# A change to a kernel

A Trainium2 kernel in raw Bass. Each change is traced through the code before it is run; then its result is given, and at the end why.

## The inputs

From the reference program:

~~~python
D_MODEL = 1024
BATCH = 1
SEQ = 512
DEPTH = 1
N_META = 16
BLOCK = 128
WINDOW = 128
HEAD_DIM = 64
A_HEADS = D_MODEL // 256
A_V_DIM = 2 * HEAD_DIM
A_WIDTH = A_HEADS * A_V_DIM
B_HEADS = D_MODEL // 128
B_KV_HEADS = max(1, B_HEADS // 4)
B_GROUP = B_HEADS // B_KV_HEADS
B_WIDTH = B_HEADS * HEAD_DIM
D_FF = -(-8 * D_MODEL // (3 * 256)) * 256
EPS = 1e-6
QA_W = A_HEADS * 2 * HEAD_DIM
KA_W = A_HEADS * 2 * HEAD_DIM
VA_W = A_WIDTH
QB_W = B_WIDTH
KB_W = B_KV_HEADS * HEAD_DIM
VB_W = B_KV_HEADS * HEAD_DIM
GATE_W = D_MODEL
PROJ_W = QA_W + KA_W + VA_W + QB_W + KB_W + VB_W + 2 * GATE_W
DEPTH_2 = 2
N_A_LAYERS = (DEPTH_2 + 1) // 2
N_C_LAYERS = DEPTH_2 // 2
D_FF_2 = 4 * D_MODEL
NEG = -1e30
CONV_WIDTH = D_MODEL // 2
CONV_GROUPS = 8
CONV_K = 3
MLA_HEADS = 8
MLA_NOPE = 64
MLA_ROPE = 32
MLA_V = 64
MLA_KV_RANK = 256
MLA_Q_RANK = 3 * MLA_KV_RANK
ROPE_THETA = 10000.0
MLA_Q_BLOCK = 128
A_IN = 3 * CONV_WIDTH + MLA_Q_RANK + MLA_KV_RANK + MLA_ROPE
NSA_HEADS = 16
def setup_inputs(seed=0):
    out = dict(first_inputs(seed))
    for name, value in second_inputs(seed + 1).items():
        if name != "x":
            out[name + "_2"] = value
    return out
def setup_inputs(seed=0):
    import zlib
    import numpy as np
    out = dict(_drawn_inputs(seed))
    spreads = {}
    factors = {'subln_gain': 3.862,
     'sink_logits': 8.0,
     'a_q_norm_2': 8.0,
     'a_kv_norm_2': 4.289,
     'c_cmp_pe_k_2': 8.0}
    for name, (base, spread) in spreads.items():
        noise = np.random.default_rng([zlib.crc32(name.encode()), seed]).standard_normal(out[name].shape)
        drawn = base * np.exp(spread * noise) if base else spread * noise
        out[name] = __import__('jax').numpy.asarray(drawn.astype(out[name].dtype))
    for name, factor in factors.items():
        out[name] = (out[name] * factor).astype(out[name].dtype)
    return out
~~~

## The kernel

This version passes the check below. Parts that the changes do not touch are left out, as marked.

~~~python
from collections import defaultdict
from contextlib import ExitStack
import numpy as np
import concourse.bass as bass
from concourse import mybir
from concourse.alu_op_type import AluOpType as ALU
ACT = mybir.ActivationFunctionType
AX = mybir.AxisListType
F32 = mybir.dt.float32
F16 = mybir.dt.float16
BF16 = mybir.dt.bfloat16
P = 128
T = 512
NQ = T // P
M = 16
TM = T + M
D = 1024
KD = D // P
HD = 64
# ... lines 20 to 26 left out
NCMP = 31
NCP = 32
# ... lines 29 to 31 left out
TPU = 8
UW = TPU * P
RAW = 6
WR = 8
LOOK = 6
LEAD = 4
# ... lines 38 to 43 stand in the diff
    def tile(self, j, k):
        if self.name in LEADS and j < LEAD:
            return self.tau0 + k * LEAD + j
        return self.tau0 + (j * self.k + k if self.kind == "T" else k * self.width)
class Plan:
    def __init__(self):
        self.st, self.order = {}, []
# ... lines 51 to 58 stand in the diff
            if kind == "T":
                if name in LEADS:
                    for kk in range(k):
                        for j in range(LEAD):
                            self.step(self.tau, 1, kk == k - 1)
# ... lines 64 to 66 left out
            else:
                for t in range(n):
                    for kk in range(k):
                        tau = self.tau + kk * width
# ... lines 71 to 82 left out
        self.n_units = -(-self.tau // TPU)
        self.bank, self.before = [], []
        turn, last = 0, {}
        for s in self.order:
            for j in range(s.n):
                if s.name in SIX:
# ... lines 89 to 94 stand in the diff
                self.before.append(last.get(b, -1))
                self.bank.append(b)
# ... lines 97 to 112 left out
    def step(self, tau, width, last):
# ... lines 114 to 117 left out
        if last:
            self.out_ms.append(self.ms)
            self.out_tau.append(tau)
            self.o += 1
        if ends:
# ... lines 123 to 130 stand in the diff
       ("cv", "T", 12, KD, 1), ("ckv", "T", 2, KD, 1), ("kr", "T", 1, KD, 1), ("cq", "T", 6, KD, 1),
# ... lines 132 to 139 stand in the diff
       ("ckv", 2), ("cq", 6), ("kr", 1), ("kn", 4), ("qr", 2), ("qn", 4), ("ymla", 4), ("p1", 8), ("h0", KFF2), ("p2", 8), ("z", 4), ("pe", 1),
       ("ks", 2), ("kw", 2), ("hid", 2), ("q2", 8), ("ynsa", 8), ("p3", 8), ("h1", KFF2)]
# ... lines 142 to 149 left out
PL = Plan()
# ... lines 151 to 173 left out
        self.kind, self.j, self.half, self.b = kind, j, half, b
# ... lines 175 to 180 left out
        self.n_units = len(self.keys) + self.extra
# ... lines 182 to 185 left out
        self.slots, self.pre, self.ahead = [], [], ahead
        self.values, self.todo = [], defaultdict(list)
        self.branches = kinds[0].branches
        self.c0, self.u0 = c, u
# ... lines 190 to 234 left out
        return t if t is not None and t.kind.name in ("diff", "win") else None
# ... lines 236 to 273 left out
RUNS = make_runs()
# ... lines 275 to 282 left out
N_YC = 8
KC0 = 96
KCW = KC0 + P
KM0 = 32
# ... lines 287 to 317 left out
    half = 16
# ... lines 319 to 328 left out
        for half in range(2):
# ... lines 330 to 345 left out
        for half in range(2):
# ... lines 347 to 356 left out
        for kb in range(NQ):
# ... lines 358 to 363 left out
    for kb in range(NQ):
# ... lines 365 to 391 left out
def build_program(nc, x_in, stream, consts, params, aux, out):
    ctx = ExitStack()
    with ctx:
        def sb(name, shape, dt=F32):
            return ctx.enter_context(nc.sbuf_tensor(name, shape, dt))
        def sem(name):
            return ctx.enter_context(nc.semaphore(name))
# ... lines 399 to 401 left out
        X = sb("X", [P, KD, TM])
        xx = sb("xx", [P, KD, 2, TM], F16)
        xx32 = xx[:, :, :, :].rearrange("p a b c -> p (a b c)").bitcast(F32).rearrange("p (a b) -> p a b", a=KD)
        xa = [xx[:, :, 0, :], xx[:, :, 1, :]]
        sq = sb("sq", [P, 2, TM])
        acc = sb("acc", [P, TM])
        rs = sb("rs", [P, TM])
        rn = sb("rn", [P, NQ + 1])
# ... lines 410 to 426 left out
        nlam = sb("nlam", [P, 1])
# ... lines 428 to 464 left out
        vd, at = view(at, [2, NQ, T])
        vmd, at = view(at, [4, P])
# ... lines 467 to 471 left out
        k1w, at = view(at, [2, T], F16)
# ... lines 473 to 475 left out
        vw, at = view(at, [NQ, 3 * HD])
        vmw, at = view(at, [P])
        ya4, _ = view(qd0, [4, 2, T], F16)
        yb4, _ = view(qw0, [4, 2, T], F16)
        ya_, yb_ = ([a[:, :, x, :] for x in range(2)] for a in (ya4, yb4))
# ... lines 481 to 499 left out
        vz, at = view(0, [NQ, 2, 6 * HD])
# ... lines 501 to 555 left out
                q = {"diff": q2d, "win": q2w, "nsa": q2h}[t.kind.name][:, t.tile, :]
# ... lines 557 to 563 left out
        pT = ctx.enter_context(nc.psum_tensor("pT", [P, 2, 512], F32))
        pO = ctx.enter_context(nc.psum_tensor("pO", [P, 2, 512], F32))
# ... lines 566 to 574 left out
        mm_done = sem("mm_done")
        evicted = sem("evicted")
# ... lines 577 to 587 left out
        dve_chain = sem("dve_chain")
# ... lines 589 to 627 left out
        S = PL.st
# ... lines 629 to 631 left out
        def out_bank(o):
            b = PL.bank[o]
            return pS[:, b, :] if b < 4 else (pT, pO)[b - 4][:, 0, :]
# ... lines 635 to 697 left out
        def _(pe):
            unit = [-1]
            def weights(tau, n=1):
                u = tau // TPU
                if u != unit[0]:
                    pe.wait_ge(lo_split, u + 1)
                    unit[0] = u
                a = (tau % TPU) * P
                return w_hi[:, u % WR, a:a + n * P], w_lo[:, u % WR, a:a + n * P]
            def bank_free(o):
                if PL.before[o] >= 0:
                    pe.wait_ge(evicted, PL.before[o] + 1)
            def out_T(s, j, rhs, n_cols=T, meta=None, rhs_wait=None, inside=None):
                o = s.o0 + j
                bank_free(o)
                ps = out_bank(o)[:, 0:n_cols]
                for k in range(s.k):
                    if inside is not None and k == s.k - 4:
                        inside()
                    if rhs_wait is not None:
                        pe.wait_ge(rhs_ready, rhs_wait + k + 1)
                    tau = s.tile(j, k)
                    wh, wl = weights(tau)
                    ah, al = rhs(0, k), rhs(1, k)
                    f, l = k == 0, k == s.k - 1
                    if meta is not None:
                        mps, mr = meta
                        pe.matmul(mps, wh, mr(0, k), start=f, stop=False)
                        pe.matmul(mps, wh, mr(1, k), start=False, stop=False)
                        pe.matmul(mps, wl, mr(0, k), start=False, stop=l)
                    pe.matmul(ps, wh, ah, start=f, stop=False)
                    pe.matmul(ps, wh, al, start=False, stop=False)
                    mm = pe.matmul(ps, wl, ah, start=False, stop=l)
# ... lines 731 to 754 stand in the diff
            def lead(s, name, then):
                r = PL.r[name]
                for k in range(s.k):
                    pe.wait_ge(rhs_hi, r + k + 1)
                    for j in range(LEAD):
# ... lines 760 to 762 left out
                        wh, wl = weights(s.tile(j, k))
# ... lines 764 to 767 left out
                    for j in range(LEAD):
                        tau = s.tile(j, k)
                        wh, wl = weights(tau)
                        mm = pe.matmul(out_bank(s.o0 + j), wh, xa[1][:, k, 0:T], start=False, stop=k == s.k - 1)
                        if (tau, 0) in PL.marks:
                            mm.then_inc(mm_done, 1)
# ... lines 774 to 783 left out
            def norm_sum(name, meta=False):
# ... lines 785 to 789 left out
                mm.then_inc(norm_mm, 1)
            def norm_spread(name, meta=False):
# ... lines 792 to 794 left out
                pe.matmul(pT[:, 1, :], ones[:, :], diag[:, 0:T], start=True, stop=True).then_inc(norm_wide, 1)
# ... lines 796 to 803 left out
            def direct_norm(name):
# ... lines 805 to 816 left out
                mm.then_inc(norm_wide, 1)
# ... lines 818 to 825 left out
            def extra_scores(kind, n, c):
                ring_free("nat", c)
                ps = nat_bank(c)
                for tile in range(2 * KINDS[kind].tiles):
                    for qi in (range(NQ) if kind != "nsa" else (n,)):
                        if kind == "nsa":
                            at, w, k0 = tile * NCP, NCP, KC0
                        else:
                            at, w, k0 = (tile * NQ + qi) * M, M, KM0
# ... lines 835 to 837 left out
                        mm = pe.matmul(ps[:, at:at + w], q2[:, qs], k2[:, k0:k0 + w], start=False, stop=True)
                mm.then_inc(nat_scored, 1)
            def nat_scores(t, i):
# ... lines 841 to 845 left out
                for qi, c0, k0, n in t.nat[i]:
# ... lines 847 to 850 left out
                    if t.kind.name == "win":
                        b0 = P - qi * P + k0
                        mm = pe.matmul(ps[:, c0:c0 + n], sident[:, 4 * t.half + t.j, :], near[:, b0:b0 + n], start=False, stop=True)
                    elif t.kind.name == "diff":
                        mm = pe.matmul(ps[:, d:d + P], sident[:, 2 * t.j + 1, :], near[:, P:2 * P], start=False, stop=True)
                    else:
                        mm = pe.matmul(ps[:, d:d + P], identb[:, :], causal[:, :], start=False, stop=True)
# ... lines 858 to 865 stand in the diff
                if i == len(t.keys):
                    k0, w = (KC0, NCP) if t.kind.name == "nsa" else (KM0, KM0)
                    for half in range(2):
                        blk = 2 * (t.j % 2) + half if t.kind.name == "nsa" else half
                        at = k0 - w * blk
                        for x, (q, k) in enumerate(extra_passes(t.kind.name, 2 * t.j + half)):
                            mm = pe.matmul(ps, k[:, at:at + P], q, start=half == 0 and x == 0, stop=half == 1 and x == 1)
                    mm.then_inc(key_scored, 1)
                    return
                for kb, c0, q0, n in t.keys[i]:
# ... lines 876 to 879 left out
                    if t.kind.name == "win":
                        b0 = P - kb * P + q0
                        mm = pe.matmul(ps[:, c0:c0 + n], sident[:, 4 * t.half + t.j, :], near[:, b0:b0 + n], start=False, stop=True)
                    elif t.kind.name == "diff":
                        mm = pe.matmul(ps[:, d:d + P], sident[:, 2 * t.j + 1, :], near[:, P:2 * P], start=False, stop=True)
                    else:
                        mm = pe.matmul(ps[:, d:d + P], causal[:, :], identb[:, :], start=False, stop=True)
                mm.then_inc(key_scored, 1)
            def unit_values(us):
# ... lines 889 to 900 left out
                for n_, (kb, c0, q0, n) in enumerate(t.keys[i]):
                    for u in us:
# ... lines 903 to 905 left out
                        mm = pe.matmul(o[rows, q0:q0 + n], values(t, kb), tmp[:, u % 4, c0:c0 + n], start=new, stop=False,
                                       skip_group_check=t.paired)
                        if n_ == len(t.keys[i]) - 1:
                            mm.then_inc(unit_av, 1)
            def turn_lse(t):
# ... lines 911 to 913 left out
                    e = (t.tile - 1 + (8 if t.kind.name == "win" else 0)) // 2 - 1
# ... lines 915 to 917 left out
                for qi in range(NQ):
                    mm = pe.transpose(t16[:, qi * P:(qi + 1) * P], lse_cols[:, qi, :], identh[:, :])
                mm.then_inc(lse_turned, 1)
# ... lines 921 to 929 stand in the diff
                    if t is not None and t.first:
                        pe.wait_ge(lse_rows, t.lse + 1 + t.paired)
                    elif t is not None and not t.paired:
                        pe.wait_ge(lse_rows, t.lse + 1)
                    e = run.ended(s - 2)
                    if e is not None and e.kind.name == "diff":
                        if run.turned(s - 1):
                            pe.wait_ge(lse_rows, run.turned(s - 1).lse + 1)
                        sum_squares(e.j)
                    for i in range(run.steps(s)):
                        now = run.unit(s, i)
                        if now:
                            key_scores(*now)
                        if i == 1 and run.turned(s):
# ... lines 944 to 949 stand in the diff
                    unit_values(us)
            xm = lambda q, k: xa[q][:, k, T:TM]
            full = lambda q, k: xa[q][:, k, :]
            pe.wait_ge(basics_ready, 1)
            lead(S["qa"], "x0", "qb")
            for j in range(2, 4):
                out_T(S["qb"], j, xr)
# ... lines 957 to 972 stand in the diff
                if n == 0:
                    pe.wait_ge(rhs_ready, PL.r["mrg"])
                out_T(S[f"mrg_a{n}"], 0, of(ya_))
                out_T(S[f"mrg_b{n}"], 0, of(yb_))
            for j in range(KD):
                out_T(S["wo"], j, of(mg), rhs_wait=None if j else PL.r["mrg"])
# ... lines 979 to 981 left out
            for j in range(KD):
                out_T(S["ffd"], j, of(ffh), rhs_wait=None if j else PL.r["ff"],
# ... lines 984 to 994 left out
            def rope(n, o):
                pe.wait_ge(evicted, o + 1)
# ... lines 997 to 1010 left out
            out_T(S["qr"], 0, of(cqs), rhs_wait=PL.r["cq"])
# ... lines 1012 to 1019 left out
            pe.wait_ge(evicted, S["qn"].o0 + 1)
# ... lines 1021 to 1025 left out
            def mlp(lay, p_in, h, m):
# ... lines 1027 to 1029 left out
                for j in range(KD):
                    out_T(S[f"dn{lay}"], j, of(ffh), rhs_wait=None if j else PL.r[h],
# ... lines 1032 to 1038 left out
            for c, name in enumerate(("ck1", "cv1")):
# ... lines 1040 to 1043 left out
                for k in range(CL):
                    tau = s.tile(0, k)
                    wh, wl = weights(tau)
# ... lines 1047 to 1052 left out
                    pe.matmul(ps, wh, rh, start=f, stop=False)
                    pe.matmul(ps, wh, rl, start=False, stop=False)
                    mm = pe.matmul(ps, wl, rh, start=False, stop=l)
                    if (tau, 0) in PL.marks:
# ... lines 1057 to 1063 stand in the diff
            pe.wait_ge(rhs_ready, PL.r["hid"] + 2)
            wh, wl = weights(s.tau0)
            for a in range(2):
                ps = out_bank(s.o0)[0:NCMP, a * P:(a + 1) * P]
                hh, hl = (hid[q][:, 1, a * NCMP:(a + 1) * NCMP] for q in range(2))
                pe.matmul(ps, hh, wh, start=True, stop=False)
                pe.matmul(ps, hl, wh, start=False, stop=False)
# ... lines 1071 to 1080 stand in the diff
            direct_norm("mc")
            mlp(1, "p3", "h1", "md")
        @block.scalar
        def _(act):
            n_hi = [0]
            stop = [S["mrg_ga0"].tau0]
            def split_hi(tau_last, look=LOOK + 1, most=WR):
                need, most = tau_last // TPU + 1, n_hi[0] + most
                while n_hi[0] < min(max(need, min(need + look, stop[0] // TPU)), max(need, most)):
                    u = n_hi[0]
                    act.wait_ge(raw_loaded[u % RAW], 16 * (u // RAW + 1))
                    if u >= WR:
                        act.wait_ge(mm_done, PL.unit_ms[u - WR])
                    act.activation(w_hi[:, u % WR, :], w_raw[:, u % RAW, :], ACT.Copy, scale=WS).then_inc(hi_split, 1)
                    n_hi[0] += 1
            def out_of(s, j=0):
                split_hi(PL.out_tau[s.o0 + j], most=splits(s, j))
            def hi(r, dst, a, scale=1.0):
                act.activation(dst, a, ACT.Identity, scale=scale).then_inc(rhs_hi, 1)
            def hi_parts(name, dst):
                for n, (a, j) in enumerate(dst):
                    out_of(S[name], n)
                    act.wait_ge(evicted, S[name].o0 + n + 1)
# ... lines 1104 to 1108 left out
            def norm_copy(name, after_mm=True, meta=False, to=None):
# ... lines 1110 to 1114 left out
                act.activation(to[:, 0:T], pT[:, 1, :], ACT.Copy, scale=f).then_inc(rs_ready, 1)
            def head_parts(name, j, dst):
                out_of(S[name], j)
                act.wait_ge(evicted, S[name].o0 + j + 1)
                for half in range(2):
                    rows = head_rows(half)
                    ins = act.activation(dst(half)[rows], src[rows, j % 2, :], ACT.Identity)
                ins.then_inc(rhs_hi, 1)
# ... lines 1123 to 1148 left out
                act.wait_ge(lse_in, t.tile + 1 + (8 if t.kind.name == "win" else 0))
# ... lines 1150 to 1152 left out
                    act.wait_ge(lse_sum, t.tile + 1 + (8 if t.kind.name == "win" else 0))
# ... lines 1154 to 1156 left out
                    if t.kind.name == "nsa" and t.tile == 0:
# ... lines 1158 to 1183 left out
            def attention(run, dst, look_tau, stop_tau):
                stop[0] = stop_tau
                for n, (kind, _, c) in enumerate(run.pre):
                    extra_exp(kind, c, n)
                    if kind == "win":
                        act.wait_ge(sink_in, 1)
                        act.activation(sink_m[:, :, :], sink_m[:, :, :], ACT.Exp).then_inc(sink_exp, 1)
                pending = None
                for s in range(-run.ahead, run.n):
                    t, nxt = run.at(s), run.at(s + run.ahead)
                    for i in range(run.steps(s)):
                        if run.unit(s, i):
                            key_exp(*run.unit(s, i))
                        if pending is not None:
                            nat_exp(pending)
                            pending = None
                        if nxt is not None and i < len(nxt.nat):
                            pending = nxt.c + i
                        e = run.ended(s - 2)
                        if i == 0 and e is not None and e.kind.name == "diff":
                            y_power(e)
                        if i == 0 and run.summed(s):
                            log_sums(run.summed(s))
                        if i == 1 and run.joined(s):
                            exp_joined(run.joined(s))
                        e = run.ended(s - 1)
                        if i == 2 and e is not None and e.kind.name == "diff":
                            y_square(e)
                        e = run.ended(s - 3)
                        if i == 0 and e is not None and e.kind.name == "diff":
                            y_scaled_hi(e, dst["diff"])
                        e = run.ended(s - 1)
                        if i == 2 and e is not None and e.kind.name != "diff":
                            y_hi(e, dst[e.kind.name])
                    if s >= run.n - WR:
                        split_hi(look_tau, most=1)
                y_hi(run.slots[-1], dst[run.slots[-1].kind.name])
# ... lines 1221 to 1232 left out
            for j in range(4):
                head_parts("qa", j, lambda half: q1d[:, 2 * j + half, :])
            for j in range(4):
# ... lines 1236 to 1244 stand in the diff
            attention(RUNS["mix"], {"diff": ya_, "win": yb_}, S["mrg_ga0"].tau0, S["awo"].tau0)
            for n in range(KD):
                for c, name in enumerate(("ga", "gb")):
                    s = S[f"mrg_{name}{n}"]
                    out_of(s)
                    act.wait_ge(evicted, s.o0 + 1)
# ... lines 1251 to 1255 left out
            for n in range(KD):
                out_of(S["wo"], n)
                act.wait_ge(evicted, S["wo"].o0 + n + 1)
# ... lines 1259 to 1261 left out
            for n in range(KFF1):
                out_of(S["ffgu"], 2 * n)
                act.wait_ge(evicted, S["ffgu"].o0 + 2 * n + 1)
# ... lines 1265 to 1268 left out
            for n in range(KD):
                out_of(S["ffd"], n)
                act.wait_ge(evicted, S["ffd"].o0 + n + 1)
# ... lines 1272 to 1311 left out
            def post_norm(s, m, g_in=None, p_name=None):
                for n in range(KD - 1):
                    out_of(s, n)
                    act.wait_ge(evicted, s.o0 + n + 1)
# ... lines 1316 to 1318 left out
                act.wait_ge(mm_done, PL.out_ms[o])
# ... lines 1320 to 1336 left out
            for j in range(4):
                out_of(S["kvc"], j)
                act.wait_ge(evicted, S["kvc"].o0 + j + 1)
# ... lines 1340 to 1345 left out
            for c, name in enumerate(("ck1", "cv1")):
# ... lines 1347 to 1349 left out
                               scale=0.7978845608028654).then_inc(act_out, 1)
                act.wait_ge(computed, PL.s["hid"] + c + 1)
# ... lines 1352 to 1363 stand in the diff
            act.wait_ge(gate_exp, 1)
            act.activation(gates, gate_t[:, 0, :, :], ACT.Ln, bias=ones[:, 0:1]).then_inc(gate_ln, 1)
            attention(RUNS["nsa"], {"nsa": [x[:, :, 0:T] for x in xa]}, S["cwo"].tau0, PL.n_units * TPU)
            post_norm(S["cwo"], "mc", "g_mpre1", "p3")
# ... lines 1368 to 1370 left out
        def _(dve):
# ... lines 1372 to 1375 left out
            def formed(s, j):
                split_lo(PL.out_tau[s.o0 + j], look=0)
                dve.wait_ge(mm_done, PL.out_ms[s.o0 + j])
            def link(ins):
                chain[0] += 1
                return ins.then_inc(dve_chain, 1)
# ... lines 1382 to 1391 left out
            def out_of(s, j=0):
                o = s.o0 + j
                split_lo(PL.out_tau[o], most=splits(s, j))
                dve.wait_ge(mm_done, PL.out_ms[o])
                return out_bank(o)
# ... lines 1397 to 1451 left out
            def evict_N(s, t, dst, w, rcol):
                ps = out_of(s, t)
                dve.tensor_scalar(dst, ps[:, 0:w], rcol, None, ALU.mult).then_inc(evicted, 1)
# ... lines 1455 to 1477 left out
            def moved(s, j):
                dve.wait_ge(evicted, s.o0 + j + 1)
# ... lines 1480 to 1491 left out
            def head_parts(name, n, hi_, lo_, again=None, f=1.0, r=rs):
                s, r0 = S[name], PL.r[name]
                for j in range(n + 1):
                    if j < n:
                        ps = out_of(s, j)
                        if last_lo[0]:
                            dve.wait_ge(rhs_ready, last_lo[0])
                        dve.scalar_tensor_tensor(out=src[:, j % 2, :], in0=ps, scalar=f, in1=r[:, 0:T], op0=ALU.mult,
                                                 op1=ALU.mult).then_inc(evicted, 1)
                    if j:
                        moved(s, j - 1)
                        head_lo(r0 + j - 1, lambda half: hi_(j - 1, half), lambda half: lo_(j - 1, half),
                                again and (lambda half: again(j - 1, half)), j - 1)
# ... lines 1505 to 1589 left out
            def split_lse(t):
# ... lines 1591 to 1609 left out
                for n, (x, y) in enumerate(((b, a), (a, c), (c, None))):
                    ins = dve.tensor_copy(lse_pieces(t, n), x)
                    if n == 2:
                        ins.then_inc(lse_split, 1)
# ... lines 1614 to 1624 left out
            def y_to_mean(t):
                dve.wait_ge(y_summed, t.j + 1)
                dve.tensor_scalar(sq[:, 0, 0:T], pT[:, 1, :], 1.0 / P, EPS, ALU.mult, ALU.add).then_inc(y_mean, 1)
# ... lines 1628 to 1633 left out
            def y_scale(t):
# ... lines 1635 to 1637 left out
                sync()
                dve.scalar_tensor_tensor(out=r1, in0=y_bank(t.y), scalar=lam[:, 3:4], in1=r0, op0=ALU.mult,
# ... lines 1640 to 1649 stand in the diff
                    dve.wait_ge(gate_ln, 1)
                    link(dve.tensor_tensor(gates, gates, gate_t[:, 1, :, :], ALU.subtract))
                    dve.wait_ge(cbias_t_loaded, 16)
                sync()
                for s in range(-run.ahead, run.n):
                    t, nxt = run.at(s), run.at(s + run.ahead)
                    for i in range(run.steps(s)):
                        e = run.ended(s - 2)
                        if i == 0 and e is not None and e.kind.name == "diff":
                            y_to_mean(e)
                        if i == 2 and run.turned(s):
# ... lines 1661 to 1666 stand in the diff
                        if i == 0 and run.joined(s):
                            join_max(run.joined(s))
                        if i == 2 and run.summed(s):
                            split_lse(run.summed(s))
                        if i == 2 and run.joined(s):
                            join_sum(run.joined(s))
                        e = run.ended(s - 2)
                        if i == 1 and e is not None and e.kind.name == "diff":
                            y_correct(e)
                        if i == 2 and e is not None and e.kind.name == "diff":
                            y_scale(e)
                        e = run.ended(s - 3)
                        if i == 0 and e is not None and e.kind.name == "diff":
                            y_scaled_lo(e, dst["diff"])
                        e = run.ended(s - 1)
                        if i == 2 and e is not None and e.kind.name != "diff":
                            y_lo(e, dst[e.kind.name])
                    if s >= run.n - WR:
                        split_lo(look_tau, most=1)
                y_lo(run.slots[-1], dst[run.slots[-1].kind.name])
# ... lines 1687 to 1729 left out
            mt = tmp[:, 3, :]
            for h in range(4):
                link(dve.tensor_tensor(mt[:, h * M:(h + 1) * M], pO[:, 1, (2 + h) * M:(3 + h) * M], rs[:, T:TM], ALU.mult))
            sync()
# ... lines 1734 to 1748 stand in the diff
            sync()
            for half in range(2):
# ... lines 1751 to 1766 stand in the diff
                for c, name in enumerate(("a", "b")):
                    s = S[f"mrg_{name}{n}"]
                    ps = out_of(s)
                    dve.wait_ge(act_out, 1 + 2 * n + c + 1)
                    dve.scalar_tensor_tensor(out=tmp[:, 2 + c, :], in0=tmp[:, c, :], scalar=1.0, in1=ps, op0=ALU.add,
                                             op1=ALU.mult).then_inc(evicted, 1)
# ... lines 1773 to 1775 left out
            def residual(s, n, f):
                ps = out_of(s, n)
                dve.scalar_tensor_tensor(out=X[:, n, 0:T], in0=ps, scalar=f, in1=X[:, n, 0:T], op0=ALU.mult,
                                         op1=ALU.add).then_inc(evicted, 1)
# ... lines 1780 to 1926 left out
            for c, name in enumerate(("ck1", "cv1")):
# ... lines 1928 to 1930 left out
                dve.tensor_scalar(tmp[:, 0, 0:nc2], ps[:, 0:nc2], 1.0 / WS, cst[:, c:c + 1], ALU.mult,
                                  ALU.add).then_inc(evicted, 1)
# ... lines 1933 to 1941 left out
                dve.scalar_tensor_tensor(out=src[:, c, 0:nc2], in0=tmp[:, 2, 0:nc2], scalar=1.0, in1=zz, op0=ALU.add,
                                         op1=ALU.mult).then_inc(computed, 1)
# ... lines 1944 to 1957 stand in the diff
            kcs = slice(KC0, KC0 + NCMP)
# ... lines 1959 to 1962 left out
            for g in range(4):
                rows = head_rows(g % 2)
                link(dve.tensor_copy(kc1[aux_part(g % 2), g, kcs], kc1[rows, g, kcs]))
                ins = dve.tensor_tensor(kc2[rows, g, kcs], tmp[rows, 0, g // 2 * NCMP:(g // 2 + 1) * NCMP], kc1[rows, g, kcs],
# ... lines 1967 to 1969 left out
            ins.then_inc(evicted, 1)
            ps = out_of(S["cv2"], 0)
            for gp in range(2):
                for blk in range(4):
                    g = 2 * gp + blk % 2
                    ins = dve.tensor_scalar(vcz[blk * NCP:blk * NCP + NCMP, 2 * gp + blk // 2, blk % 2 * HD:(blk % 2 + 1) * HD],
# ... lines 1976 to 1978 left out
            ins.then_inc(evicted, 1)
            for t in range(NQ):
                evict_N(S["gt"], t, gates[:, t, :], 48, rn[:, t:t + 1])
            for t in range(NQ):
                moved(S["gt"], t)
            link(dve.tensor_scalar(gate_t[:, 1, :, :], gates, 38.0, 0.0, ALU.add, ALU.min))
# ... lines 1985 to 1991 stand in the diff
        @block.sync
        def _(sp):
# ... lines 1994 to 2009 left out
            for half in range(2):
# ... lines 2011 to 2014 left out
                sp.dma_start(k2d[rows, half::2, :], aux[:, a:b].unsqueeze(1).broadcast_to([HD, 4, T])).then_inc(aux_d_loaded, 16)
            u1 = S["cv"].tau0 // TPU + 8
            units(RAW, u1)
            sp.wait_ge(mm_done, PL.out_ms[S["cv"].o0 - 1])
# ... lines 2019 to 2036 left out
            sp.wait_ge(mm_done, PL.out_ms[S["kvc"].o0 - 1])
# ... lines 2038 to 2044 left out
            for g in range(4):
# ... lines 2046 to 2052 stand in the diff
            sp.dma_start(cbias_t.rearrange("p a b -> p (a b)"), consts[:, a:b]).then_inc(cbias_t_loaded, 16)
            units(u3, PL.n_units)
# ... lines 2055 to 2085 left out
    kc, vc, ks, vs, kw, vw = (cw[:, 1024 + 256 * n:1280 + 256 * n] for n in range(6))
    s["kvc"], s["ks"], s["kw"] = np.concatenate([kc, vc], 1), ks, kw
    s["vv"] = np.concatenate([vs, vw], 1)
    gt = cw[:, 2560:].reshape(D, 3, 16)
    gt = np.stack([gt[:, (1, 2, 0), nsa_head(j, half)] for j in range(N_YC) for half in range(2)], 1).reshape(D, 48)
# ... lines 2091 to 2098 left out
    cwo = i["c_w_out_2"][0].reshape(16, HD, D)
# ... lines 2100 to 2145 left out
~~~

## The check

Each version is built for the chip and then run in the instruction-level simulator with its race detector on. The run must end, and the outputs must be finite and agree with the reference within bounds. A version can fail by a data race, a semaphore race, a deadlock, NaN or inf, wrong values, a read of memory that it has not written, or a refusal by the build. The simulator fills memory that was never written with NaN and refuses most reads of bytes that still belong to an earlier tile.

## Change 1, to the kernel above

~~~diff
--- before.py
+++ after.py
@@ -38,6 +38,8 @@
 LEADS = ("qa", "ffgu", "cv", "up0", "kvc", "up1")
 SIX = ("ffgu", "cv", "up0", "up1")
 SPARE = ("ks", "qb")
+HOME = {"ck2": 4, "cv2": 5}
+INSIDE = {"va": 0, "vb": NQ, "vv": 0}
 class Stage:
     def __init__(self, name, kind, n, k, width, o0, tau0):
         self.name, self.kind, self.n, self.k, self.width, self.o0, self.tau0 = name, kind, n, k, width, o0, tau0
@@ -51,8 +53,10 @@
         self.o = self.tau = self.ms = 0
         self.out_ms, self.unit_ms, self.out_tau, self.marks = [], {}, [], set()
         for name, kind, n, k, width in STAGES:
-            if kind == "N":
-                self.tau += (-self.tau) % width
+            while kind == "N" and self.tau % width:
+                self.tau += 1
+                if self.tau % TPU == 0:
+                    self.unit_ms[self.tau // TPU - 1] = self.ms
             s = Stage(name, kind, n, k, width, self.o, self.tau)
             self.st[name] = s
             self.order.append(s)
@@ -89,6 +93,10 @@
                     b = j % 6
                 elif s.name in SPARE:
                     b = 4 + j if j < 2 else turn % 4
+                elif s.name in HOME:
+                    b = HOME[s.name]
+                elif s.name in INSIDE:
+                    b = (INSIDE[s.name] + j) % 3
                 else:
                     b = turn % 4
                 turn = b + 1 if b < 4 else turn
@@ -123,8 +131,8 @@
             self.unit_ms[tau // TPU] = self.ms
         self.tau += width
 STAGES = (
-    [("qa", "T", 4, KD, 1), ("qb", "T", 4, KD, 1), ("ka", "T", 4, KD, 1), ("va", "N", NQ, KD, 4),
-     ("kb", "T", 1, KD, 1), ("vb", "N", NQ, KD, 1)]
+    [("qa", "T", 4, KD, 1), ("qb", "T", 4, KD, 1), ("ka", "T", 4, KD, 1), ("kb", "T", 1, KD, 1),
+     ("va", "N", NQ, KD, 4), ("vb", "N", NQ, KD, 1)]
     + [x for n in range(KD) for x in ((f"mrg_ga{n}", "T", 1, KD, 1), (f"mrg_gb{n}", "T", 1, KD, 1),
                                       (f"mrg_a{n}", "T", 1, 4, 1), (f"mrg_b{n}", "T", 1, 4, 1))]
     + [("wo", "T", KD, KD, 1), ("ffgu", "T", 2 * KFF1, KD, 1), ("ffd", "T", KD, KFF1, 1),
@@ -132,8 +140,8 @@
        ("kn", "T", 4, 2, 1), ("qr", "T", 2, 6, 1), ("vm", "N", NQ, 2, 4), ("qn", "T", 4, 6, 1),
        ("awo", "T", KD, KD, 1), ("up0", "T", KFF2, KD, 1), ("dn0", "T", KD, KFF2, 1),
        ("kvc", "T", 4, KD, 1), ("ks", "T", 2, KD, 1), ("kw", "T", 2, KD, 1), ("ck1", "T", 1, CL, 1), ("cv1", "T", 1, CL, 1),
-       ("q2", "T", 8, KD, 1), ("vv", "N", NQ, KD, 4),
-       ("ck2", "T", 1, 1, 1), ("cv2", "T", 1, 1, 1), ("gt", "N", NQ, KD, 1),
+       ("q2", "T", 8, KD, 1), ("ck2", "T", 1, 1, 1), ("cv2", "T", 1, 1, 1), ("gt", "N", NQ, KD, 1),
+       ("vv", "N", NQ, KD, 4),
        ("cwo", "T", KD, KD, 1), ("up1", "T", KFF2, KD, 1), ("dn1", "T", KD, KFF2, 1)]
 )
 RHS = [("x0", 8), ("qa", 4), ("qb", 4), ("ka", 4), ("kb", 1), ("ya", 4), ("yb", 4), ("mrg", 8), ("x1", 8), ("ff", KFF1), ("xb", 8), ("conv", 4),
@@ -731,24 +739,27 @@
                     if (tau, 0) in PL.marks:
                         mm.then_inc(mm_done, 1)
             def out_N(s, lhs, meta=None):
+                for t in range(NQ):
+                    tile_N(s, lhs, t, 0, s.k, meta if t == 0 else None)
+            def tile_N(s, lhs, t, k0, k1, meta=None):
                 w = s.width * P
-                for t in range(NQ):
+                if k0 == 0:
                     bank_free(s.o0 + t)
-                    ps = out_bank(s.o0 + t)[:, 0:w]
-                    a = slice(t * P, (t + 1) * P)
-                    for k in range(s.k):
-                        tau = s.tile(0, k)
-                        wh, wl = weights(tau, s.width)
-                        f, l = k == 0, k == s.k - 1
-                        if meta is not None and t == 0:
-                            pe.matmul(meta, lhs(0, k)[:, T:TM], wh, start=f, stop=False)
-                            pe.matmul(meta, lhs(0, k)[:, T:TM], wl, start=False, stop=False)
-                            pe.matmul(meta, lhs(1, k)[:, T:TM], wh, start=False, stop=l)
-                        pe.matmul(ps, lhs(0, k)[:, a], wh, start=f, stop=False)
-                        pe.matmul(ps, lhs(0, k)[:, a], wl, start=False, stop=False)
-                        mm = pe.matmul(ps, lhs(1, k)[:, a], wh, start=False, stop=l)
-                        if (tau, t) in PL.marks:
-                            mm.then_inc(mm_done, 1)
+                ps = out_bank(s.o0 + t)[:, 0:w]
+                a = slice(t * P, (t + 1) * P)
+                for k in range(k0, k1):
+                    tau = s.tile(0, k)
+                    wh, wl = weights(tau, s.width)
+                    f, l = k == 0, k == s.k - 1
+                    if meta is not None:
+                        pe.matmul(meta, lhs(0, k)[:, T:TM], wh, start=f, stop=False)
+                        pe.matmul(meta, lhs(0, k)[:, T:TM], wl, start=False, stop=False)
+                        pe.matmul(meta, lhs(1, k)[:, T:TM], wh, start=False, stop=l)
+                    pe.matmul(ps, lhs(0, k)[:, a], wh, start=f, stop=False)
+                    pe.matmul(ps, lhs(0, k)[:, a], wl, start=False, stop=False)
+                    mm = pe.matmul(ps, lhs(1, k)[:, a], wh, start=False, stop=l)
+                    if (tau, t) in PL.marks:
+                        mm.then_inc(mm_done, 1)
             def of(a):
                 return lambda q, k: a[q][:, k, 0:T]
             xr = of(xa)
@@ -858,8 +869,12 @@
                 mm.then_inc(nat_scored, 1)
             def key_scores(t, i):
                 u = t.u[i]
+                if u == RUNS["mix"].u0:
+                    pe.wait_ge(evicted, S["vb"].o0 + NQ)
                 if u == RUNS["mla"].u0:
                     pe.wait_ge(evicted, S["qn"].o0 + NQ)
+                if u == RUNS["nsa"].u0:
+                    pe.wait_ge(evicted, S["vv"].o0 + NQ)
                 if u >= 3:
                     pe.wait_ge(key_exped, u - 2)
                 ps = pS[:, u % 3, :]
@@ -921,9 +936,22 @@
             def sum_squares(j):
                 pe.wait_ge(y_squared, j + 1)
                 pe.matmul(pT[:, 1, :], ones[:, :], sq[:, 0, 0:T], start=True, stop=True).then_inc(y_summed, 1)
-            def attention(run):
+            def values_mix(x):
+                if x == 0:
+                    pe.wait_ge(rhs_ready, PL.r["kb"] + 1)
+                if x < 12:
+                    tile_N(S["va"], full, 1 + x // 4, x % 4 * 2, x % 4 * 2 + 2)
+                elif x < 16:
+                    tile_N(S["vb"], full, x - 12, 0, KD, pO[0:M, 1, 0:P] if x == 12 else None)
+            def values_nsa(x):
+                if x + 1 < 16:
+                    tile_N(S["vv"], full, (x + 1) // 4, (x + 1) % 4 * 2, (x + 1) % 4 * 2 + 2)
+            def attention(run, beside=None):
+                x = 0
                 for kind, n, c in run.pre:
                     extra_scores(kind, n, c)
+                    beside(x)
+                    x += 1
                 left = list(run.values)
                 for s in range(-run.ahead, run.n):
                     t, nxt = run.at(s), run.at(s + run.ahead)
@@ -944,6 +972,9 @@
                             turn_lse(run.turned(s))
                         if nxt is not None and i < len(nxt.nat):
                             nat_scores(nxt, i)
+                            if s < 0 and beside is not None:
+                                beside(x)
+                                x += 1
                         while now and left[0][-1] <= now[0].u[now[1]] - 2:
                             unit_values(left.pop(0))
                 for us in left:
@@ -957,16 +988,14 @@
             pe.wait_ge(rs_ready, 1)
             for j in range(4):
                 out_T(S["ka"], j, xr, meta=(pO[:, 1, (2 + j) * M:(3 + j) * M], xm))
-            out_N(S["va"], full, meta=pT[0:M, 1, :])
             out_T(S["kb"], 0, xr, meta=(pO[:, 1, 0:M], xm))
             pe.wait_ge(evicted, S["qb"].o0 + 2)
-            out_N(S["vb"], full, meta=pO[0:M, 0, 0:P])
+            tile_N(S["va"], full, 0, 0, KD, pO[0:M, 0, :])
             pe.wait_ge(tables_ready, 1)
-            pe.wait_ge(evicted, S["vb"].o0 + NQ)
-            pe.wait_ge(rhs_ready, PL.r["kb"] + 1)
+            pe.wait_ge(evicted, S["kb"].o0 + 1)
             pe.wait_ge(zeroed, ZERO_WIN)
             pe.wait_ge(aux_d_loaded, 16 * 4)
-            attention(RUNS["mix"])
+            attention(RUNS["mix"], values_mix)
             for n in range(KD):
                 out_T(S[f"mrg_ga{n}"], 0, xr)
                 out_T(S[f"mrg_gb{n}"], 0, xr)
@@ -1057,7 +1086,6 @@
                         mm.then_inc(mm_done, 1)
             for j in range(8):
                 out_T(S["q2"], j, xr)
-            out_N(S["vv"], full)
             out_T(S["ck2"], 0, lambda q, k: hid[q][:, 0, 0:2 * NCMP], n_cols=2 * NCMP, rhs_wait=PL.r["hid"])
             s = S["cv2"]
             bank_free(s.o0)
@@ -1071,10 +1099,11 @@
                 mm = pe.matmul(ps, hh, wl, start=False, stop=True)
             mm.then_inc(mm_done, 1)
             out_N(S["gt"], full)
+            tile_N(S["vv"], full, 0, 0, 2)
             pe.wait_ge(evicted, S["gt"].o0 + NQ)
             pe.wait_ge(rhs_ready, PL.r["q2"] + 8)
             pe.wait_ge(aux_loaded, 16 * 10)
-            attention(RUNS["nsa"])
+            attention(RUNS["nsa"], values_nsa)
             pe.wait_ge(rhs_ready, PL.r["p3"])
             for j in range(KD):
                 out_T(S["cwo"], j, xr, inside=None if j < KD - 1 else lambda: early_sum("mc"))
@@ -1236,9 +1265,9 @@
                 head_parts("qb", j, lambda half: q1w[:, 2 * j + half, :])
             for j in range(4):
                 head_parts("ka", j, lambda half: k1d[:, 2 * j + half, :])
+            head_parts("kb", 0, lambda half: k1w[:, half, :])
             for t in range(NQ):
                 out_of(S["va"], t)
-            head_parts("kb", 0, lambda half: k1w[:, half, :])
             for t in range(NQ):
                 out_of(S["vb"], t)
             act.preload_act_table_set("natural_log_exp_and_others")
@@ -1352,12 +1381,12 @@
                 hi(PL.r["hid"] + c, hid[0][:, c, 0:2 * NCMP], src[:, c, 0:2 * NCMP], 0.5)
             for j in range(8):
                 head_parts("q2", j, lambda half: q1h[:, 2 * j + half, :])
-            for t in range(NQ):
-                out_of(S["vv"], t)
             out_of(S["ck2"], 0)
             out_of(S["cv2"], 0)
             for j in range(NQ):
                 out_of(S["gt"], j)
+            for t in range(NQ):
+                out_of(S["vv"], t)
             act.preload_act_table_set("natural_log_exp_and_others")
             act.wait_ge(gate_in, 1)
             act.activation(gate_t[:, 0, :, :], gates, ACT.Exp, scale=-1.0).then_inc(gate_exp, 1)
@@ -1640,10 +1669,42 @@
                                          op1=ALU.mult).then_inc(y_scaled, 1)
             def y_scaled_lo(t, dst):
                 lo(PL.r[t.kind.rhs] + t.j, dst[1][:, t.j, :], src[:, t.j % 2, :], dst[0][:, t.j, :])
-            def attention(run, dst, look_tau, stop_tau):
-                stop[0] = stop_tau
+            def values_mix(g):
+                if g in (2, 6, 10):
+                    value_a((g + 2) // 4)
+                elif 11 <= g < 15:
+                    value_b(g - 11)
+            def values_nsa(g):
+                if g in (3, 7, 11):
+                    value_c((g + 1) // 4)
+            def value_a(t):
+                evict_N(S["va"], t, vd[:, 0, t, :], T, rn[:, t:t + 1])
+                moved(S["va"], t)
+                link(dve.tensor_scalar(vd[:, 1, t, :], vd[:, 0, t, :], nlam[:, :], None, ALU.mult))
+            def value_b(t):
+                if t == 0:
+                    formed(S["vb"], 0)
+                    for half in range(2):
+                        c = slice(half * HD, (half + 1) * HD)
+                        link(dve.tensor_scalar(vmw[half * KM0:half * KM0 + M, c], pO[0:M, 1, c], rn[0:M, NQ:NQ + 1], None, ALU.mult))
+                ps = out_of(S["vb"], t).rearrange("p (a d) -> p a d", d=HD)[:, 0:2, :]
+                dve.tensor_scalar(vw[:, t, :].rearrange("p (a d) -> p a d", d=HD)[:, 0::2, :], ps, rn[:, t:t + 1], None,
+                                  ALU.mult).then_inc(evicted, 1)
+            def value_c(t):
+                ps = out_of(S["vv"], t).rearrange("p (c d) -> p c d", d=2 * HD)
+                for half in range(2):
+                    to = vz[:, t, :, :].rearrange("p b (g d) -> p (b g) d", g=2)[:, :, 2 * HD * half:2 * HD * half + HD]
+                    ins = dve.tensor_scalar(to, ps[:, :, HD * half:HD * (half + 1)], rn[:, t:t + 1], None, ALU.mult)
+                    if half == 0:
+                        link(ins)
+                ins.then_inc(evicted, 1)
+            def attention(run, dst, look_tau, stop_tau, beside=None):
+                g = 0
                 for n, (kind, qi, c) in enumerate(run.pre):
                     extra_max(kind, qi, n, c)
+                if run.slots[0].kind.name == "nsa":
+                    value_c(0)
+                stop[0] = stop_tau
                 for n, (kind, qi, c) in enumerate(run.pre):
                     extra_sum(kind, qi, n, c)
                 if run.slots[0].kind.name == "nsa":
@@ -1661,6 +1722,9 @@
                             lse_to_rows(run.turned(s))
                         if nxt is not None and i < len(nxt.nat):
                             nat_max(nxt, i)
+                            if s < 0 and beside is not None:
+                                beside(g)
+                                g += 1
                         now = run.unit(s, i)
                         if now and now[0].kind.name == "nsa" and now[1] == len(now[0].keys):
                             cmp_bias(now[0])
@@ -1734,15 +1798,6 @@
             for h in range(4):
                 for half in range(2):
                     meta_keys(km1d, km2d, 2 * h + half, half, mt[:, h * M:(h + 1) * M])
-            formed(S["va"], 0)
-            for h in range(4):
-                a = pT[0:M, 1, h * P:(h + 1) * P]
-                link(dve.tensor_scalar(vmd[0:M, h, :], a, rn[0:M, NQ:NQ + 1], None, ALU.mult))
-                link(dve.tensor_scalar(vmd[KM0:KM0 + M, h, :], a, rn[0:M, NQ:NQ + 1], nlam[0:M, :], ALU.mult, ALU.mult))
-            for t in range(NQ):
-                evict_N(S["va"], t, vd[:, 0, t, :], T, rn[:, t:t + 1])
-                moved(S["va"], t)
-                link(dve.tensor_scalar(vd[:, 1, t, :], vd[:, 0, t, :], nlam[:, :], None, ALU.mult))
             formed(S["kb"], 0)
             dve.wait_ge(zeroed, ZERO_WIN)
             link(dve.tensor_tensor(mt[:, 0:M], pO[:, 1, 0:M], rs[:, T:TM], ALU.mult))
@@ -1751,16 +1806,14 @@
                 meta_keys(km1w, km2w, half, half, mt[:, 0:M])
             head_parts("kb", 1, lambda j, half: k1w[:, half, :], lambda j, half: k2w[head_rows(half), half, :],
                        lambda j, half: k1w[aux_part(half), half, :])
-            formed(S["vb"], 0)
-            for half in range(2):
-                c = slice(half * HD, (half + 1) * HD)
-                link(dve.tensor_scalar(vmw[half * KM0:half * KM0 + M, c], pO[0:M, 0, c], rn[0:M, NQ:NQ + 1], None, ALU.mult))
-            for t in range(NQ):
-                ps = out_of(S["vb"], t).rearrange("p (a d) -> p a d", d=HD)[:, 0:2, :]
-                dve.tensor_scalar(vw[:, t, :].rearrange("p (a d) -> p a d", d=HD)[:, 0::2, :], ps, rn[:, t:t + 1], None,
-                                  ALU.mult).then_inc(evicted, 1)
+            formed(S["va"], 0)
+            for h in range(4):
+                a = pO[0:M, 0, h * P:(h + 1) * P]
+                link(dve.tensor_scalar(vmd[0:M, h, :], a, rn[0:M, NQ:NQ + 1], None, ALU.mult))
+                link(dve.tensor_scalar(vmd[KM0:KM0 + M, h, :], a, rn[0:M, NQ:NQ + 1], nlam[0:M, :], ALU.mult, ALU.mult))
+            value_a(0)
             sync()
-            attention(RUNS["mix"], {"diff": ya_, "win": yb_}, S["mrg_ga0"].tau0, S["awo"].tau0)
+            attention(RUNS["mix"], {"diff": ya_, "win": yb_}, S["mrg_ga0"].tau0, S["awo"].tau0, values_mix)
             for n in range(KD):
                 for c, name in enumerate(("ga", "gb")):
                     evict(S[f"mrg_{name}{n}"], 0, tmp[:, c, :])
@@ -1944,14 +1997,6 @@
                 lo(PL.r["hid"] + c, hid[1][:, c, 0:nc2], src[:, c, 0:nc2], hid[0][:, c, 0:nc2], 0.5)
             head_parts("q2", 8, lambda j, half: q1h[:, 2 * j + half, :], lambda j, half: q1h[aux_part(half), 2 * j + half, :],
                        lambda j, half: q2h[head_rows(half), 2 * j + half, :], 0.125)
-            for t in range(NQ):
-                ps = out_of(S["vv"], t).rearrange("p (c d) -> p c d", d=2 * HD)
-                for half in range(2):
-                    to = vz[:, t, :, :].rearrange("p b (g d) -> p (b g) d", g=2)[:, :, 2 * HD * half:2 * HD * half + HD]
-                    ins = dve.tensor_scalar(to, ps[:, :, HD * half:HD * (half + 1)], rn[:, t:t + 1], None, ALU.mult)
-                    if half == 0:
-                        link(ins)
-                ins.then_inc(evicted, 1)
             ps = out_of(S["ck2"], 0)
             link(dve.tensor_scalar(tmp[:, 0, 0:nc2], ps[:, 0:nc2], 1.0 / WS, None, ALU.mult))
             sync()
@@ -1985,7 +2030,7 @@
             sync()
             dve.tensor_scalar(gates, gates, -38.0, None, ALU.max).then_inc(gate_in, 1)
             dve.wait_ge(cbias_loaded, 16)
-            attention(RUNS["nsa"], {"nsa": [x[:, :, 0:T] for x in xa]}, S["cwo"].tau0, PL.n_units * TPU)
+            attention(RUNS["nsa"], {"nsa": [x[:, :, 0:T] for x in xa]}, S["cwo"].tau0, PL.n_units * TPU, values_nsa)
             post_norm(S["cwo"], "mc", "g_post1", "p3", "g_mpre1")
             mlp(1, "p3", "h1", "md")
             post_norm(S["dn1"], "md", "g_mpost1", "out")
@@ -2046,7 +2091,7 @@
                 rows = aux_part(g % 2)
                 sp.dma_start(k2h[rows, :, g, :], aux[:, ka_:ke].rearrange("p (a b) -> p a b", a=2)).then_inc(aux_loaded, 16)
                 sp.dma_start(kc2[rows, g, :], aux[:, ca_:ce]).then_inc(aux_loaded, 16)
-            u3 = S["vv"].tau0 // TPU
+            u3 = S["ck2"].tau0 // TPU
             units(u2, u3)
             sp.wait_ge(mm_done, PL.out_ms[S["cv1"].o0])
             a, b = CONST["cmpbias_t"]
~~~

### Trace

1. Hunks in order.
- `HOME` sends ck2 to bank 4 and cv2 to bank 5. `INSIDE` sends va, vb and vv to banks 0 to 2.
- Padding before an "N" stage now records `unit_ms` at a crossed unit end.
- Stages are reordered: kb before va; ck2, cv2, gt before vv.
- `out_N` is split into `tile_N` over ranges of k.
- `key_scores` gains waits on `evicted` for the first unit of mix and nsa.
- PE `attention` gets `beside`, called after each pre item and each nat score with s < 0.
- The va meta product moves to `pO[0:M, 0, :]`, the vb one to `pO[0:M, 1, 0:P]`.
- ACT reorders its `out_of` calls. DVE gets `value_a`, `value_b`, `value_c`, called from attention, and `stop[0] = stop_tau` moves down a little.
- The sync queue takes `u3` from ck2.

2. Padding. Weights up to vb fill units exactly: qa 0-3, qb 4-7, ka 8-11, kb 12, va 13-16, vb 17, so mrg_ga0 begins at tau 144, unit 18. Later kn has 8 tiles and qr 12, so vm starts at 4 mod 8 provided ckv and kr start on a unit. q2 then ends at 4 mod 8, gt ends at 6 mod 8, and two tiles of padding reach 0 mod 8. Does the crossed unit lose its release value? The new loop writes `self.unit_ms[self.tau // TPU - 1] = self.ms` after the last gt mark, so its reuse waits for gt. Old end 6 mod 8 and new end 0 mod 8 round to the same unit count. `u3` names the same tau as the old vv start.

3. Order of marks. PE issues va tile 0 with k 0..7, then tile 1 as k 0-2, 2-4, 4-6, 6-8, and so on: t outside, k inside, as before. `mm_done` keeps the planned order. Evictions run kb, va, vb and q2, ck2, cv2, gt, vv, matching the stage order.

4. Pairing PE and DVE in mix. If there are two pre items (diff, win), x = g + 2 after nat g. Tile 1 of va ends at x = 3, g = 1, and DVE takes it at g = 2. Tile 3 ends at x = 11, g = 9, taken at g = 10. vb tile 0 is x = 12, g = 10, taken at g = 11; tile 3 is x = 15, g = 13, taken at g = 14. For nsa with four pre items, vv tile 1 ends at x = 6, g = 2, taken at 3; tile 3 ends at x = 14, g = 10, taken at 11. These orders are mutually consistent.

5. Banks. va uses 0,1,2,0 and vb 1,2,0,1. vb tile 2 in bank 0 at g = 12 needs va tile 3 evicted, which is g = 10. vb tile 3 needs vb tile 0, g = 11. Key units use `u % 3`; could they meet these tiles? `pe.wait_ge(evicted, S["vb"].o0 + NQ)` precedes the first key unit, and the vv form does so for nsa. The nat ring banks are left out.

6. Meta products. pO bank 0 held a qb output; `pe.wait_ge(evicted, S["qb"].o0 + 2)` precedes the va meta. pO bank 1 held ka and kb meta sums, read by DVE before kb's eviction, and PE waits for `S["kb"].o0 + 1`. The vb meta is read in `value_b(0)` before vb's first eviction, and y accumulation starts after all four. Both reads are DVE, legal for PSUM.

7. `beside(x)` in the pre loop has no None guard. The mla call is left out; it breaks only if mla has pre items, and `extra_scores` is shaped for diff, win and nsa. Nothing printed shows mla pre items.

8. Weight splitting inside attention. `value_a` calls `evict_N`, whose `out_of` runs `split_lo(PL.out_tau[o], most=splits(s, j))`. Previously every va and vb call ran with stop at mrg_ga0. Now DVE attention executes `stop[0] = stop_tau`, which is `S["awo"].tau0`, before the nat loop. What does the low split then ask for? The `split_lo` body is left out; `split_hi` has the target `min(need + look, stop[0] // TPU)`, limited by `n_hi[0] + most`. With the same shape, va tile 1 has need 17 and a target near 23, no longer 18. By ka's last output need was 12 and lookahead 6 already allows 18 units, so the low count is likely 18 at that point.

9. Can ACT supply unit 18? Before attention ACT's stop is `S["mrg_ga0"].tau0`, so its count ends at 18. In ACT `attention`, splitting appears only under `if s >= run.n - WR: split_hi(look_tau, most=1)`. At s < 0 ACT issues exponentials of nat scores, which depend on DVE's maxima. If DVE splits unit 18 at g = 2, it waits for `hi_split` 19; ACT waits for the later maxima, PE waits for the nat ring, and nothing advances.

10. The condition is `splits(s, j)` above zero for one of va 1-3 or vb 0-3. Its body is left out. It is a per-output allowance used on both engines, and vb 0 does enter a new unit. In nsa only `value_c(0)` runs under the old stop; `value_c(1)` at g = 3 runs with stop `PL.n_units * TPU`, while ACT has stopped at cwo. The same exposure occurs there. A zero allowance for these outputs would close both.

11. Lifetimes. vv reads xa at s < 0, while the nsa output writes xa only from ended slots, later on the PE-dependent chain. `vd[:, 1, t, :]` is written by a linked DVE operation; the first value matmul follows `lse_rows`, produced after later DVE syncs. Neither gives a fault.

12. Weighing: banks, marks and padding close. The riskiest alteration is the lookahead split under a raised stop, where DVE may need high halves that ACT makes only near the run's end. With a positive allowance it stops on every schedule, first in the mix run. The forecast is a deadlock, held with reserve because `splits` and `split_lo` are not printed.

Verdict before the run: it deadlocks (chance of passing: 42 in 100).

### Result

The version failed with a data race.

~~~text
PsumBankConflict: PSUM bank conflict (core 0): DVE READ(pO) and the earlier PE WRITE(pO) both use PSUM bank 7, partitions 0-31, and nothing orders them: the earlier instruction is PE instruction #436 and engine DVE is only synchronized with PE instructions through #391.
Prior Instruction I-604 :  PE Matmult out=[dt.float32@pO_set+512:[[1024, 128], [1, 16]]] in=[dt.float16@xx_set+7904:[[8448, 128], [1, 16]], dt.float16@w_lo_set+4992:[[8192, 128], [1, 128]]] start_tensor_calc=False stop_tensor_calc=True tile_size=(128, 128) tile_position=(0, 0) 
Current Instruction I-15284 : DVE TensorTensor out=[dt.float32@tmp_set+1536:[[2048, 128], [1, 16]]] in=[dt.float32@pO_set+544:[[1024, 128], [1, 16]], dt.float32@rs_set+512:[[528, 128], [1, 16]]] op=AluOpType.mult  update:S[dve_chain]++1
  F
~~~

## Trying a fix

The message sets a DVE read at pO+544, which is `pO[:, 1, 2 * M:3 * M]`, the first ka meta product, against PE #436, the write of the kb meta product at pO+512. Both are bank 7. At w_lo+4992 the weight is slot 4, tile 7: kb's tau 103. Six matmuls per k put kb's first at #392, so DVE has waited for ka's last, #391, and no further. The `STAGES` line and the moved `out_N(S["va"], ...)` set it off: kb now follows ka directly, and its likely bank, 2, asks only for an eviction of ka. A repair has to order kb's matmuls against all four ka reads. DVE evicts ka before them, so it can wait for kb there; PE then waits for kb's eviction before the vb product.

~~~diff
--- before.py
+++ after.py
@@ -1793,4 +1793,5 @@
                        lambda j, half: k1d[aux_part(half), 2 * j + half, :])
             mt = tmp[:, 3, :]
+            formed(S["kb"], 0)
             for h in range(4):
                 link(dve.tensor_tensor(mt[:, h * M:(h + 1) * M], pO[:, 1, (2 + h) * M:(3 + h) * M], rs[:, T:TM], ALU.mult))
@@ -1799,5 +1800,4 @@
                 for half in range(2):
                     meta_keys(km1d, km2d, 2 * h + half, half, mt[:, h * M:(h + 1) * M])
-            formed(S["kb"], 0)
             dve.wait_ge(zeroed, ZERO_WIN)
             link(dve.tensor_tensor(mt[:, 0:M], pO[:, 1, 0:M], rs[:, T:TM], ALU.mult))
~~~

With `formed(S["kb"], 0)` ahead of the first ka read, all bank 7 writes precede all five DVE reads, and the next write waits for kb's eviction. The new wait can hang only if kb needs something that DVE does later; it needs unit 12, which `formed` splits, and likely one ka eviction already made. The main risk is the one of steps 8 to 10: `splits` may ask for unit 18 under the raised stop, a deadlock that this race would have hidden. Chance of passing: 62 in 100.

The patched version deadlocked.

~~~text
DeadlockException: Deadlock detected!
simulate(): machine quiescent with 56 timeline(s) still parked — deadlock:
  core 0 I-12198: parked on DeviceAcquire { device: Engine { engine: Activation, component: WAIT_STAGE }, role: OTHER, parts: DeviceParts { mask: 65535, mode: 0 } }
  core 0 I-12198: parked on SemWait { wait: SyncWait { sync_type: semaphore, id: 155, ant_name: Some("nat_maxed"), wait_mode: sem_ge_imm, wait_value: Some(6), wait_reg: None }, receive_overhead_ns: 8 }
  core 0 I-12200: parked on DeviceAcquire { device: Engine { engine: Activation, component: WAIT_STAGE }, role: OTHER, parts: DeviceParts { mask: 65535, mode: 0 } }
  core 0 I-12202: parked on DeviceAcquire { device: Engine { engine: Activation, component: WAIT_STAGE }, role: OTHER, parts: DeviceParts { mask: 65535, mode: 0 } }
[cut]
~~~

### A second try, on top of the first

The first try's race is gone; the deadlock that it hid now shows. ACT is parked on `nat_maxed` 6 (the list is cut). The mix run comes first, with two pre items likely counted, so the sixth maximum is g = 3: DVE stopped after g = 2, where `beside` calls `value_a(1)`. That is steps 8 and 9. `stop[0] = stop_tau` has raised DVE's limit from unit 18 to awo, so the split in `evict_N` likely asks for unit 18. Its high half ACT makes only under `if s >= run.n - WR:`, behind the missing maximum. `value_c(1)` in nsa is exposed alike. DVE must keep the old stop through all value evictions, which end before s = 0, and raise it at the late splits, where ACT supplies high halves. Units through 17 suffice for va and vb.

~~~diff
--- before.py
+++ after.py
@@ -1705,5 +1705,4 @@
                 if run.slots[0].kind.name == "nsa":
                     value_c(0)
-                stop[0] = stop_tau
                 for n, (kind, qi, c) in enumerate(run.pre):
                     extra_sum(kind, qi, n, c)
@@ -1747,4 +1746,5 @@
                             y_lo(e, dst[e.kind.name])
                     if s >= run.n - WR:
+                        stop[0] = stop_tau
                         split_lo(look_tau, most=1)
                 y_lo(run.slots[-1], dst[run.slots[-1].kind.name])
~~~

Under the old stop the value evictions ask for no unit beyond 17 in mix, and only for units before cwo's first in nsa; ACT has those before either attention. From s = run.n - WR on, DVE and ACT split in step as before the change. This relies on run.n being at least 8 where values are evicted, so that the stop rises after the last of them. Left are faults that the deadlock hid: a ring or bank order in either run, or a late race in nsa. Chance of passing: 72 in 100.

The patched version passed the check.

Both causes are borne out in the simulator; the patched version was not run on a chip. The patch cures both faults, giving up the overlap of the ka meta reads, and of the DVE work behind them, with kb's matmuls. "A repair has to order" is too strong: another bank would also do. So is "DVE must keep the old stop": step 10's zero allowance would also do. The split's demand was guessed from left-out lines. The nsa side was never tested alone.

## Why change 1 failed

The rule, from the PSUM page of the Trainium skill, is that two engines on one bank and quadrant must be ordered, whatever the columns.

Before the change, va stood between ka and kb. By `b = turn % 4` ka takes banks 2, 3, 0, 1, va the same, and kb bank 2. So kb's `bank_free` waited for va tile 0's eviction, which DVE issues after the ka meta reads.

The stall has a rule of its own: inside a loop where one engine waits for the other's results, DVE may ask only for high halves that ACT splits without needing a later DVE result.

A chip is exposed to the race too: where the accesses overlap, the PSUM page reports an error status and mostly wrong data for the reader.

The trace in hindsight. Step 6 missed the race. Its "PE waits for `S["kb"].o0 + 1`" is true, but that wait is issued after kb's matmuls, so it protects the later vb meta and not the ka meta sums from kb's own write. Step 5 gave banks for va and vb but none for kb. Running `b = turn % 4` under both stage orders shows kb's predecessor changing from va tile 0 to ka tile 0. Step 12's "banks, marks and padding close" is therefore false for the banks.

Steps 8 and 9 found the second fault, a stall from the raised `stop[0]`, and the deciding point of step 9, that DVE would ask at g = 2 for a unit that ACT had not split, agrees with the second run. The forecast of a deadlock named a real fault; the race ended the first run before it could show.

To carry over. When a stage is moved in a plan that assigns banks by turn, recompute which eviction its `bank_free` now waits for, and check that this wait, or another before the stage's matmuls, still follows every read of side results sharing a PSUM bank with the stage's meta output, whatever the columns, or that those reads wait for the stage's matmuls. When outputs are moved into a loop, check too that the lookahead allowed there is one that the other engine can supply.
